# A change to a kernel

A Trainium2 kernel in raw Bass. Each change is traced through the code before it is run; then its result is given, and at the end why.

## The inputs

From the reference program:

~~~python
D_MODEL = 1024
BATCH = 1
SEQ = 1024
DEPTH = 2
DEC_BATCH = 8
DEC_SEQ = 8
PAST_LEN = 8192
PAGE_SIZE = 128
HEAD_DIM = 64
A_WIDTH = D_MODEL // 4
B_WIDTH = D_MODEL // 2
C_WIDTH = D_MODEL - A_WIDTH - B_WIDTH
A_HEADS = A_WIDTH // HEAD_DIM
B_HEADS = B_WIDTH // HEAD_DIM
B_KV_HEADS = B_HEADS // 2
C_HEADS = C_WIDTH // HEAD_DIM
MIX_WIDTH = A_WIDTH + B_WIDTH + C_WIDTH
IDX_HEADS = 8
IDX_DIM = 64
TOPK_MAX = 256
Q_BLOCK = 128
ROT_DIM = HEAD_DIM // 4
ROPE_THETA = 500000.0
MLSTM_CHUNK = 64
DECAY_LORA = 64
AAA_LORA = 64
GATE_LORA = 128
RWKV_LN_EPS = 64e-5
NORM_EPS = 1e-6
D_FF = ((8 * D_MODEL + 767) // 768) * 256
A_SPLITS = (A_WIDTH, A_WIDTH, A_WIDTH, A_WIDTH, 2 * A_HEADS)
B_SPLITS = (B_WIDTH, B_KV_HEADS * HEAD_DIM, B_KV_HEADS * HEAD_DIM,
            IDX_HEADS * IDX_DIM, IDX_DIM, IDX_HEADS)
C_SPLITS = (C_WIDTH, C_WIDTH, C_WIDTH, DECAY_LORA, AAA_LORA, GATE_LORA)
A_PROJ = sum(A_SPLITS)
B_PROJ = sum(B_SPLITS)
C_PROJ = sum(C_SPLITS)
~~~

The reference program's inputs, by name, type and shape:

~~~text
x_prompt: float32 [1, 1024, 1024]
x_sample: float32 [8, 8, 1024]
cache_k: float32 [2, 640, 128, 4, 64]
cache_v: float32 [2, 640, 128, 4, 64]
cache_idx_k: float32 [2, 640, 128, 64]
state_mlstm_C: float32 [2, 8, 4, 64, 64]
state_mlstm_n: float32 [2, 8, 4, 64]
state_mlstm_m: float32 [2, 8, 4]
state_rwkv_shift: float32 [2, 8, 1024]
state_rwkv_S: float32 [2, 8, 4, 64, 64]
page_table: int32 [8, 64]
norm_mix: float32 [2, 1024]
w_in: float32 [2, 1024, 3664]
mlstm_gate_b: float32 [2, 8]
mlstm_norm: float32 [2, 256]
rwkv_mu: float32 [2, 1024]
rwkv_w0: float32 [2, 256]
rwkv_w2: float32 [2, 64, 256]
rwkv_a0: float32 [2, 256]
rwkv_a2: float32 [2, 64, 256]
rwkv_g2: float32 [2, 128, 256]
rwkv_k_k: float32 [2, 256]
rwkv_k_a: float32 [2, 256]
rwkv_r_k: float32 [2, 4, 64]
rwkv_ln_w: float32 [2, 256]
rwkv_ln_b: float32 [2, 256]
w_out: float32 [2, 1024, 1024]
norm_ffn: float32 [2, 1024]
w_gate: float32 [2, 1024, 2816]
w_up: float32 [2, 1024, 2816]
w_down: float32 [2, 2816, 1024]
norm_final: float32 [1024]
~~~

## The kernel

This version passes the check below. Parts that the changes do not touch are left out, as marked.

~~~python
from contextlib import ExitStack
import math
import numpy as np
import concourse.bass as bass
from concourse import mybir
F32 = mybir.dt.float32
U32 = mybir.dt.uint32
I32 = mybir.dt.int32
ALU = mybir.AluOpType
ACT = mybir.ActivationFunctionType
AX = mybir.AxisListType.X
P = 128
# ... lines 13 to 16 left out
DB = 8
DT = 8
NS = DB * DT
# ... lines 20 to 31 left out
TOPK = 256
PAGE = 128
NPAGES = 64
PAST = NPAGES * PAGE
HALF = PAST // 2
# ... lines 37 to 53 left out
class Stage:
# ... lines 55 to 60 left out
    def sb(self, name, shape, dt=F32):
        return self.ctx.enter_context(self.nc.sbuf_tensor(name, shape, dt, allow_name_mangling=True))
    def ps(self, name, shape):
        return self.ctx.enter_context(self.nc.psum_tensor(name, shape, F32, allow_name_mangling=True))
    def sem(self, name):
        s = self.nc.alloc_semaphore(name=f"{name}_{self.nc.next_id()}")
        self.sems.append(s)
        return s
# ... lines 69 to 78 left out
    def __init__(self, eng, sem, base=0):
        self.eng, self.sem, self.base, self.n = eng, sem, base, 0
# ... lines 81 to 89 left out
def all_rows(ap, n=P):
    return ap.partition_broadcast(n)
# ... lines 92 to 105 left out
def stage_project(nc, l, io, sc, const):
    NCH = len(PROJ_CHUNKS)
    NPLAIN, NROT, NTURNED = 5, 2, 11
    with Stage(nc) as st:
# ... lines 110 to 123 left out
        pt = [st.ps(f"pt{i}", [P, 4, P]) for i in range(2)]
        g_loaded, sumsq, root, normed, xT_psum, xT_ready, chunk_done, chunk_out, chain_s, rotated, turned, turned_out, t_stored = (st.sem(n) for n in (
# ... lines 126 to 128 left out
        x_loaded, c_loaded, stored = ([st.sem(f"{n}{b}") for b in range(2)] for n in ("x_loaded", "cs_loaded", "stored"))
        with nc.Block() as block:
# ... lines 131 to 256 left out
            def _(pe):
                ident = const["ident"][:, :]
# ... lines 259 to 300 left out
        with nc.Block() as block:
            @block.sync
            def _(sp):
# ... lines 304 to 308 left out
                for name, k in (("k", "k"), ("v", "v"), ("idx_k", "ik")):
                    flat = "o b t h d -> (o b t) (h d)" if name != "idx_k" else "o b t d -> (o b t) d"
# ... lines 311 to 317 left out
def stage_mlstm(nc, l, io, sc, const):
    H1 = HD + 1
    CHAINED = 21
    def group(seqs, W, tiles, row0, tag):
        G, L = seqs, W // seqs
        with Stage(nc) as st:
# ... lines 324 to 339 left out
            r = st.sb("rows", [AH, 4, W])
# ... lines 341 to 345 left out
            qk = st.sb("qkT", [HD, 8, W])
# ... lines 347 to 364 left out
            pS = st.ps("p_scores", [P, 512])
# ... lines 366 to 369 left out
            ident = const["ident"]
            loaded = st.sem("loaded")
# ... lines 372 to 414 left out
            T = min(tiles, 4)
            def body(i):
                S_ = st.sem
# ... lines 418 to 421 left out
                kw_r, st_p, chain_s, ms_r, rt_r, og_e, y_r = S_("kw_ready"), S_("state_psum"), S_("dve_chain"), S_("ms"), S_("root"), S_("og_exp"), S_("y_ready")
# ... lines 423 to 432 left out
                with nc.Block() as block:
# ... lines 434 to 527 left out
                    def _(dve):
                        def tile(t, b_):
# ... lines 530 to 552 left out
                            for bb in range(G):
                                s = slice(bb * L, (bb + 1) * L)
                                dve.tensor_tensor_scan(b[:, s], const["ones"][0:AH, 0:L], fr[:, 3, s], 0.0, ALU.mult, ALU.add)
                                last = dve.tensor_tensor_scan(m[:, s], fr[:, 3, s], ir[:, s], mp[:, bb:bb + 1], ALU.add, ALU.max)
# ... lines 557 to 625 left out
            stored = st.sem("stored")
# ... lines 627 to 656 left out
def stage_rwkv(nc, l, io, sc, const):
    CHAINED = 30
    def group(seqs, W, tiles, row0, tag):
# ... lines 660 to 665 left out
        with Stage(nc) as st:
# ... lines 667 to 695 left out
            X = st.sb("X", [P, CH, W])
# ... lines 697 to 709 left out
            ident = const["ident"]
# ... lines 711 to 717 left out
            loaded = st.sem("loaded")
            zeroed = st.sem("zeroed")
# ... lines 720 to 757 left out
            T = min(tiles, 4)
            def body(i):
                S_ = st.sem
# ... lines 761 to 765 left out
                var_r, std_r, y_r, chain_s, msk_r = (S_(n) for n in ("var", "std", "y_ready", "dve_chain", "masked"))
# ... lines 767 to 1038 left out
            stored = st.sem("stored")
# ... lines 1040 to 1061 left out
def stage_prompt_dsa(nc, l, io, sc, const):
    STRUCK = -3e38
    ROUNDS = TOPK // 8
    with Stage(nc) as st:
# ... lines 1066 to 1072 left out
        acc = st.sb("score", [P, SEQ])
# ... lines 1074 to 1080 left out
        ps = [st.ps(f"ps{b}", [P, 2, 512]) for b in range(2)]
        pt = st.ps("pt", [P, 2, 4, P])
        po = [st.ps(f"po{b}", [P, 512]) for b in range(2)]
        ident = const["ident"]
        k_loaded, ik_loaded, v_loaded, idx_p, idx_r, idx_used, s_p, s_r, mx_r, p_r, pt_p, pt_r, o_p, o_r, chain_s = (st.sem(n) for n in (
            "k_loaded", "ik_loaded", "v_loaded", "idx_psum", "idx_relu", "idx_added", "s_psum", "s_ready", "max_ready", "p_ready", "pT_psum", "pT_ready", "o_psum", "o_ready", "dve_chain"))
        q_loaded, stored = ([st.sem(f"{n}{b}") for b in range(2)] for n in ("q_loaded", "stored"))
        def seen(i):
            N = (i + 1) * P
            return N, [(c, min(512, N - c)) for c in range(0, N, 512)]
        def flat(bank):
            return bank[:, :, :].rearrange("p a n -> p (a n)")
        with nc.Block() as block:
# ... lines 1094 to 1113 left out
            def _(pe):
# ... lines 1115 to 1127 left out
                def score(i, h):
# ... lines 1129 to 1164 left out
            def _(act):
                def relus(i):
                    N = seen(i)[0]
# ... lines 1168 to 1174 left out
                for i in range(NT):
                    N = seen(i)[0]
                    if i + 1 < NT:
                        relus(i + 1)
                    for h in range(BH):
# ... lines 1180 to 1183 left out
                        act.activation(pr[h % 2][:, 0:N], s[h % 2][:, 0:N], ACT.Exp, bias=mx[:, 1, h:h + 1], scale=HD ** -0.5,
                                       accum_out=mx[:, 2, h:h + 1]).then_inc(p_r, 1)
# ... lines 1186 to 1190 left out
            def _(dve):
# ... lines 1192 to 1208 left out
                def strike(i, n):
                    N = seen(i)[0]
# ... lines 1211 to 1213 left out
                def make_bias(i):
                    N = seen(i)[0]
# ... lines 1216 to 1220 left out
                def mask_and_max(i, h):
                    H, N = BH * i + h, seen(i)[0]
# ... lines 1223 to 1252 left out
OFFS = 16
# ... lines 1254 to 1257 left out
def stage_sample_index(nc, l, io, sc, const):
    table = io["cache_idx_k"].rearrange("l n (c o) d -> (l n c) (o d)", o=OFFS)
    RING = 8
# ... lines 1261 to 1263 left out
    with Stage(nc) as st:
# ... lines 1265 to 1275 left out
        rows = [st.sb(f"row{b}", [DT, 2, HALF]) for b in range(2)]
        pt = [st.ps(f"pt{b}", [P, 4, P]) for b in range(2)]
# ... lines 1278 to 1280 left out
        pf = st.sb("pages_f", [P, 2 * DB])
        ident = const["ident"]
        chain_s = st.sem("dve_chain")
        loaded = st.sem("loaded")
# ... lines 1285 to 1308 left out
                chain(dve.tensor_scalar(pf[:, :], pf[:, :], float(RUNS), const["lbase"][:, 0:1], ALU.mult, ALU.add))
                for j in range(2):
                    dve.tensor_scalar(const["runs"][:, :, j], pf[:, :], const["sub"][:, j:j + 1], None, ALU.add)
                chain(dve.tensor_scalar(const["lbase"][:, :], const["lbase"][:, :], float(io["cache_k"].shape[1] * RUNS), None, ALU.add))
        st.close_sems()
        with nc.Fori(0, DB - U + 1, U) as b:
            (idx_r, q_r, kt_p, kt_r, i_p, i_r, w_p, w_r) = (st.sem(n) for n in (
                "idx_ready", "q_ready", "kT_psum", "kT_ready", "idx_psum", "relu_ready", "sum_psum", "sum_ready"))
            got = [st.sem(f"got{n}") for n in range(RING)]
            stored = [st.sem(f"stored{n}") for n in range(2)]
            with nc.Block() as block:
                @block.gpsimd
                def _(pool):
                    pool.wait_ge(idx_r, 1)
                    for g in range(4 * U):
                        if g >= RING:
                            pool.wait_ge(kt_p, 2 * (g - RING) + 2)
                        pool.indirect_dma_start(ring[g % RING][:, :], None, table,
                                                bass.IndirectOffsetOnAxis(ap=idx[:, g // 4, g % 4:g % 4 + 1], axis=0)).then_inc(got[g % RING], 16)
                @block.sync
                def _(sp):
                    for u in range(U):
                        sp.wait_ge(w_r, STEPS * (u + 1))
                        for f in range(2):
                            sp.dma_start(sc["score"][bass.ds((b + u) * DT + f * NS, DT), :], rows[u % 2][:, f, :]).then_inc(stored[u % 2], 16)
                        sp.dma_start(sc["score_new"][bass.ds((b + u) * DT, DT), :], rown[u % 2][:, :]).then_inc(stored[u % 2], 16)
# ... lines 1335 to 1337 left out
                def _(pe):
                    def turn(M):
                        g = M // 2
                        if M % 2 == 0:
                            pe.wait_ge(got[g % RING], 16 * (g // RING + 1))
                        if M >= 2:
                            pe.wait_ge(kt_r, M - 1)
# ... lines 1345 to 1347 left out
                        ins.then_inc(kt_p, 1)
                    def score(u, s):
# ... lines 1350 to 1352 left out
                        if s == 0:
                            pe.wait_ge(q_r, u + 1)
                            ins = pe.matmul(pi[J % 2][0:HD, 0:NS], iq[u % 2][0:HD, 0, :, :].rearrange("p h t -> p (h t)"), ikn[:, :], start=True, stop=True)
                        else:
                            pe.wait_ge(kt_r, M + 1)
# ... lines 1358 to 1395 left out
                def _(dve):
                    def copy_kt(M):
                        dve.wait_ge(kt_p, M + 1)
# ... lines 1399 to 1401 left out
                        dve.tensor_copy(kt[M % 2][:, :, :], pt[M % 2][:, :, :]).then_inc(kt_r, 1)
# ... lines 1403 to 1415 left out
                    def lay_queries(u):
# ... lines 1417 to 1423 left out
                        dve.tensor_copy(pk[u % 2][:, :, :].rearrange("p a t -> p (a t)"), pka[:, bass.ds(b + u, 1), :].rearrange("p o t -> p (o t)")).then_inc(q_r, 1)
# ... lines 1425 to 1441 left out
def stage_sample_select(nc, l, io, sc, const):
    BITS = 31
    N = HALF + NS
    with Stage(nc) as st:
        s = st.sb("s", [P, N])
        hit = st.sb("hit", [P, N])
        eq = st.sb("eq", [P, N])
        ones = st.sb("ones_row", [P, HALF])
        bit = st.sb("bit", [P, BITS], I32)
        bit_f = st.sb("bit_value", [P, BITS])
        thr = st.sb("thr", [P, 1], I32)
        cand = st.sb("cand", [P, 1], I32)
        keep = st.sb("keep", [P, 1], I32)
        zero = st.sb("zero", [P, 1])
# ... lines 1456 to 1462 stand in the diff
            "loaded", "filled", "counted", "total", "final_counted", "final_total", "ranked", "rank_total", "ends_ready", "table_ready", "stored", "dve_chain"))
        pair, below = const["masks"][:, HALVES, :], const["masks"][:, SECOND_HALF, :]
        new_bias = const["new_bias"]
        with nc.Block() as block:
            @block.sync
            def _(sp):
                for q in range(4):
                    sp.dma_start(s[:, q * 1024:(q + 1) * 1024], sc["score"][:, q * 1024:(q + 1) * 1024]).then_inc(loaded, 16)
                sp.dma_start(bit[:, :], io["bits"]).then_inc(loaded, 16)
                sp.dma_start(bit_f[:, :], io["bit_values"]).then_inc(loaded, 16)
# ... lines 1473 to 1480 stand in the diff
                sp.wait_ge(stored, 64)
            @block.tensor
            def _(pe):
                for k in range(BITS + 1):
# ... lines 1485 to 1490 left out
                pe.matmul(pfin[:, 3:4], below, s[:, HALF - 1:HALF], start=True, stop=True)
                pe.matmul(pfin[:, 4:5], pair, s[:, HALF - 1:HALF], start=True, stop=True).then_inc(rank_p, 1)
            @block.vector
            def _(dve):
                chain = Chain(dve, chain_s)
                def count(k, value):
                    dve.tensor_scalar(hit[:, :], s[:, :], value, 0.0, ALU.is_ge, ALU.add, accum_out=cnt[:, k:k + 1]).then_inc(counted, 1)
# ... lines 1498 to 1503 stand in the diff
                count(0, zero[:, 0:1])
                chain(dve.tensor_scalar(thr[:, :], ptot[:, 0:1], TOPK - 0.5, -1.0, ALU.is_lt, ALU.mult))
                for k in range(BITS):
                    chain(dve.tensor_tensor(cand[:, :], thr[:, :], bit[:, k:k + 1], ALU.bitwise_xor))
                    count(k + 1, cand[:, :].bitcast(F32))
                    chain(dve.scalar_tensor_tensor(out=keep[:, :], in0=ptot[:, k + 1:k + 2], scalar=TOPK - 0.5, in1=bit_f[:, k:k + 1], op0=ALU.is_ge, op1=ALU.mult))
# ... lines 1510 to 1512 left out
                dve.tensor_scalar(eq[:, 0:HALF], s[:, 0:HALF], t, 0.0, ALU.is_equal, ALU.add, accum_out=fin[:, 1:2]).then_inc(fin_c, 1)
# ... lines 1514 to 1520 left out
                rank = s
                chain(dve.tensor_tensor_scan(rank[:, 0:HALF], ones[:, :], eq[:, 0:HALF], 0.0, ALU.mult, ALU.add))
                chain(dve.scalar_tensor_tensor(out=eq[:, 0:HALF], in0=rank[:, 0:HALF], scalar=lim[:, 1:2], in1=eq[:, 0:HALF], op0=ALU.is_le, op1=ALU.mult))
                chain(dve.tensor_tensor(eq[:, 0:HALF], eq[:, 0:HALF], hit[:, 0:HALF], ALU.add))
                dve.tensor_tensor_scan(rank[:, 0:HALF], ones[:, :], eq[:, 0:HALF], 0.0, ALU.mult, ALU.add).then_inc(ranked, 1)
                dve.wait_ge(ranked, 1)
                chain(dve.tensor_tensor_scan(rank[0:NS, n], ones[0:NS, 0:NS], eq[0:NS, n], 0.0, ALU.mult, ALU.add))
                chain(dve.scalar_tensor_tensor(out=eq[0:NS, n], in0=rank[0:NS, n], scalar=lim[0:NS, 2:3], in1=eq[0:NS, n], op0=ALU.is_le, op1=ALU.mult))
                chain(dve.tensor_tensor(eq[0:NS, n], eq[0:NS, n], hit[0:NS, n], ALU.add))
                dve.tensor_scalar(new_bias[:, 0:NS], eq[0:NS, n], -1.0, -NEG, ALU.add, ALU.mult)
# ... lines 1531 to 1541 stand in the diff
    KW = KVH * HD
# ... lines 1543 to 1570 stand in the diff
        kn = st.sb("k_new", [P, 2, NS])
        vn = st.sb("v_new", [NS, KW])
        qd = st.sb("q_diag", [P, 2, GQ * STEP])
        qf = st.sb("q_rows", [P, 2, R])
        pd = st.sb("p_diag", [P, 2, GQ * STEP])
        pn = st.sb("p_new", [NS, R])
        kt = [st.sb(f"kT{b}", [P, 2, TOPK]) for b in range(2)]
        bias = st.sb("bias", [P, NKEY])
        held = st.sb("held", [P, 1])
        S = [st.sb(f"S{b}", [P, NKEY]) for b in range(2)]
        mx = [st.sb(f"mx{b}", [P, 4]) for b in range(2)]
        om = st.sb("o_masked", [R, KVH, HD])
        osum = st.sb("o_sum", [R, HD])
# ... lines 1584 to 1597 stand in the diff
        n_q = lambda t, q: t[:, :, q * R:(q + 1) * R]
        diag = lambda t: t[:, :, :].rearrange("p a (q x) -> p a q x", x=STEP)
# ... lines 1600 to 1607 stand in the diff
                for g in range(QGROUPS):
                    sp.wait_ge(y_r, g + 1)
                    for q in range(GQ):
                        row = SEQ + g * GQ + q
                        sp.dma_start(sc["y"][row:row + 1, AW:AW + BW].rearrange("o (h d) -> (o h) d", d=HD), o[g % 2][q * BH:(q + 1) * BH, :]).then_inc(stored[g % 2], 16)
                for b in range(2):
# ... lines 1614 to 1647 stand in the diff
                    if n >= 2:
                        pe.wait_ge(kt_r, n - 1)
                    for f in range(2):
                        for a in range(2):
                            ins = pe.transpose(pt[n % 2][:, a, f * P:(f + 1) * P], kb[q][:, f, a * P:(a + 1) * P], ident[:, :])
                    ins.then_inc(kt_p, 1)
                def score(g, q):
                    n = g * GQ + q
                    pe.wait_ge(kt_r, n + 1)
                    for a in range(2):
                        ins = pe.matmul(pS[g % 2][:, 0:TOPK], n_q(qd, q)[:, a, :], kt[n % 2][:, a, :], start=(q == 0 and a == 0), stop=(q == GQ - 1 and a == 1))
                    ins.then_inc(qk, 1)
                def scores(g):
                    pe.wait_ge(q_r, g + 1)
                    if g:
                        pe.wait_ge(mx_r, g)
                    pe.matmul(pb[:, 0:NS + 1], masks[0:NS, ROWS_OF + g, :], const["new_bias"][:, :], start=True, stop=True).then_inc(bias_p, 1)
# ... lines 1665 to 1671 left out
                def values(g):
                    pe.wait_ge(e_r, g + 1)
                    if g:
                        pe.wait_ge(pd_r, g)
                    for f in range(2):
                        pe.transpose(pP[:, f, :], S[g % 2][:, f * P:(f + 1) * P], ident[:, :])
                    pe.transpose(pP[0:NS, 2, :], S[g % 2][:, TOPK:NKEY], ident[:, :]).then_inc(pT_p, 1)
                    pe.wait_ge(pd_r, g + 1)
                    if g:
                        pe.wait_ge(y_r, g)
                    out = pO[:, :, :].rearrange("r k d -> r (k d)")
                    for q in range(GQ):
                        pe.wait_ge(got_v[q], 32 * (g + 1))
                        for f in range(2):
# ... lines 1686 to 1691 stand in the diff
                    if g:
                        values(g - 1)
                values(QGROUPS - 1)
            @block.scalar
            def _(act):
                def turn_in(g, q):
                    n = g * GQ + q
                    act.wait_ge(kt_p, n + 1)
                    if n >= 2:
                        act.wait_ge(qk, n - 1)
                    act.activation(kt[n % 2][:, :, :], pt[n % 2][:, :, :], ACT.Copy).then_inc(kt_r, 1)
                def exps(g):
                    act.wait_ge(mx_r, g + 1)
                    act.activation(S[g % 2][:, :], S[g % 2][:, :], ACT.Exp, bias=mx[g % 2][:, 1:2], scale=HD ** -0.5, accum_out=mx[g % 2][:, 2:3]).then_inc(e_r, 1)
                for g in range(QGROUPS):
                    for q in range(GQ):
                        turn_in(g, q)
                        if g and q == 0:
                            exps(g - 1)
                exps(QGROUPS - 1)
# ... lines 1712 to 1753 stand in the diff
                    for e in range(2):
                        r = slice(HD * e, HD * e + HD)
                        for a in range(2):
                            src = qs[r, 2 * a:2 * a + 2, g * GQ:(g + 1) * GQ].rearrange("p j q -> p q j")
                            c = 4 * a + 2 * e
                            dve.tensor_copy(diag(qd)[r, a, :, c:c + 2], src)
                            ins = dve.tensor_copy(qf[r, a, :].rearrange("p (q h) -> p q h", h=BH)[:, :, c:c + 2], src)
                    ins.then_inc(q_r, 1)
                def mask_slots(g):
                    dve.wait_ge(bias_p, g + 1)
# ... lines 1764 to 1766 left out
                def mask_and_max(g):
                    dve.wait_ge(qk, (g + 1) * GQ)
                    if g >= 2:
                        dve.wait_ge(pT_p, g - 1)
                    chain(dve.tensor_tensor_reduce(S[g % 2][:, :], pS[g % 2][:, 0:NKEY], bias[:, :], 1.0, STRUCK_OUT, ALU.add, ALU.max, mx[g % 2][:, 0:1]))
                    dve.tensor_scalar(mx[g % 2][:, 1:2], mx[g % 2][:, 0:1], -HD ** -0.5, None, ALU.mult).then_inc(mx_r, 1)
                def place_probs(g):
                    dve.wait_ge(pT_p, g + 1)
                    if g:
                        dve.wait_ge(o_p, g)
                    dve.tensor_copy(diag(pd)[:, :, :, 0:BH], pP[:, 0:2, :].rearrange("p f (q h) -> p f q h", h=BH))
                    dve.tensor_copy(pn[:, :], pP[0:NS, 2, :]).then_inc(pd_r, 1)
                def finish(g):
                    b = g % 2
                    chain(dve.reciprocal(mx[b][:, 3:4], mx[b][:, 2:3]))
                    dve.wait_ge(o_p, g + 1)
                    chain(dve.tensor_tensor(om[:, :, :], pO[:, :, :], masks[:, KV_OF, 0:KVH].unsqueeze(2).to_broadcast([R, KVH, HD]), ALU.mult))
                    chain(dve.tensor_reduce(osum[:, :], om[:, :, :].rearrange("p k d -> p d k"), AX, ALU.add))
# ... lines 1785 to 1807 stand in the diff
                place_probs(QGROUPS - 1)
                finish(QGROUPS - 1)
def stage_mix_out(nc, l, io, sc, const, nT):
    with Stage(nc) as st:
# ... lines 1812 to 1820 left out
        pt = [st.ps(f"pt{i}", [P, 4, P]) for i in range(4)]
        w_loaded, g_loaded, yT_psum, yT_ready, mixed, x_new, sumsq, root, chain_s, normed, nT_psum, nT_ready = (st.sem(n) for n in (
            "w_loaded", "g_loaded", "yT_psum", "yT_ready", "mixed", "x_new", "sumsq", "root", "dve_chain", "normed", "nT_psum", "nT_ready"))
        y_loaded, x_loaded, stored = ([st.sem(f"{n}{b}") for b in range(2)] for n in ("y_loaded", "x_loaded", "stored"))
        with nc.Block() as block:
            @block.sync
            def _(sp):
# ... lines 1828 to 1843 left out
                sp.dma_start(g[:, :], all_rows(layer(io["norm_ffn"], l)[0, :])).then_inc(g_loaded, 16)
# ... lines 1845 to 1853 left out
            def _(pe):
                ident = const["ident"][:, :]
# ... lines 1856 to 1884 left out
            def _(act):
                def turn_in(t, b, first=False):
# ... lines 1887 to 1889 left out
                    act.activation(yT[b][:, 4:8, :], pt[1][:, :, :], ACT.Copy).then_inc(yT_ready, 1)
                def norm(t, b):
                    act.wait_ge(x_new, 2 * t)
                    act.activation(sq[:, :], x[b][:, :], ACT.Square, accum_out=stat[:, 0:1]).then_inc(sumsq, 1)
# ... lines 1894 to 1896 left out
                    act.activation(nT[:, 4:8, bass.ds((t - 1) * P, P)], pt[3][:, :, :], ACT.Copy).then_inc(nT_ready, 1)
# ... lines 1898 to 1905 left out
            def _(dve):
                def turn_in(t, b, first=False):
# ... lines 1908 to 1910 left out
                    dve.tensor_copy(yT[b][:, 0:4, :], pt[0][:, :, :]).then_inc(yT_ready, 1)
# ... lines 1912 to 1918 left out
                def turn_out(t):
                    dve.wait_ge(nT_psum, 2 * t - 1)
                    dve.tensor_copy(nT[:, 0:4, bass.ds((t - 1) * P, P)], pt[2][:, :, :]).then_inc(nT_ready, 1)
# ... lines 1922 to 1940 left out
def ffn_up(nc, l, io, sc, const, nT, w_down, wd_loaded):
    NC = len(FF_COLS)
    with Stage(nc) as st:
# ... lines 1944 to 1951 left out
        gate_done, up_done, exped, gate_out, used, chain_s = (st.sem(n) for n in (
            "gate_done", "up_done", "exped", "gate_out", "used", "dve_chain"))
        stored = [st.sem(f"stored{b}") for b in range(2)]
# ... lines 1955 to 2010 left out
def ffn_down(nc, l, io, sc, const, w, w_loaded):
    with Stage(nc) as st:
# ... lines 2013 to 2015 left out
        h_loaded, x_loaded, stored = ([st.sem(f"{n}{b}") for b in range(2)] for n in ("h_loaded", "x_loaded", "stored"))
# ... lines 2017 to 2019 left out
        with nc.Block() as block:
            @block.sync
            def _(sp):
                def load(t, b):
                    sp.dma_start(h[b][:, :, :], hT[:, :, bass.ds(t * P, P)]).then_inc(h_loaded[b], 16)
# ... lines 2025 to 2074 left out
def stage_final(nc, io, sc, const):
    with Stage(nc) as st:
# ... lines 2077 to 2080 left out
        def body(i, rows, out):
# ... lines 2082 to 2084 left out
            chain_s = st.sem("dve_chain")
            normed = st.sem("normed")
            stored = st.sem("stored")
            with nc.Block() as block:
                @block.sync
                def _(sp):
                    sp.dma_start(x[:, :], rows_at(sc["x"], i * P)).then_inc(x_loaded, 16)
                    sp.dma_start(g[:, :], all_rows(io["norm_final"])).then_inc(x_loaded, 16)
                    sp.wait_ge(normed, 1)
                    sp.dma_start(out, sq[0:rows, :]).then_inc(stored, 16)
                    sp.wait_ge(stored, 16)
                @block.scalar
                def _(act):
                    act.wait_ge(x_loaded, 32)
                    act.activation(sq[:, :], x[:, :], ACT.Square, accum_out=stat[:, 0:1]).then_inc(sumsq, 1)
# ... lines 2100 to 2112 left out
INPUTS = ['x_prompt', 'x_sample', 'cache_k', 'cache_v', 'cache_idx_k', 'state_mlstm_C', 'state_mlstm_n',
# ... lines 2114 to 2122 left out
def stage_start(nc, io, sc, const):
    with Stage(nc) as st:
        filled = st.sem("filled")
        laid = st.sem("laid")
        with nc.Block() as block:
            @block.vector
            def _(dve):
# ... lines 2130 to 2132 left out
                dve.memset(const["lbase"][:, :], 0.0).then_inc(filled, 1)
            @block.sync
            def _(sp):
                sp.dma_start(sc["x"][0:SEQ, :], io["x_prompt"].rearrange("b t n -> (b t) n")).then_inc(laid, 16)
                sp.dma_start(sc["x"][SEQ:SEQ + NS, :], io["x_sample"].rearrange("b t n -> (b t) n")).then_inc(laid, 16)
                sp.dma_start(const["ident"][:, :], io["ident"]).then_inc(laid, 16)
                sp.dma_start(const["masks"][:, :, :], io["masks"].rearrange("m p n -> p m n")).then_inc(laid, 16)
                sp.dma_start(const["sub"][:, :], io["sub"]).then_inc(laid, 16)
                sp.dma_start(const["slots"][:, :], io["slots"]).then_inc(laid, 16)
# ... lines 2142 to 2144 left out
def build(nc, io):
    sc = {}
    for name, shape in (("x", (ROWS, D)), ("pa", (ROWS, A_PROJ)), ("v", (ROWS, KVH * HD)), ("iw", (ROWS, IH)),
                        ("pc", (ROWS, C_PROJ)), ("prev", (ROWS + 1, C_PROJ)), ("k", (ROWS, KVH * HD)),
# ... lines 2149 to 2155 stand in the diff
    sc["ikT"] = sc["turned"][10]
    with ExitStack() as ctx:
        const = {}
        for name, shape in (("ident", [P, P]), ("eps", [P, 1]), ("ones", [P, P]), ("lneps", [P, 1]),
                            ("masks", [P, NMASK, P])):
            const[name] = ctx.enter_context(nc.sbuf_tensor("c_" + name, shape, F32))
        const["lbase"] = ctx.enter_context(nc.sbuf_tensor("c_lbase", [P, 1], F32))
# ... lines 2163 to 2165 left out
        const["slots"] = ctx.enter_context(nc.sbuf_tensor("c_slots", [P, NSLOT], F32))
# ... lines 2167 to 2182 left out
    return np.concatenate([np.cos(ang), np.sin(ang)], axis=1).astype(np.float32)
# ... lines 2184 to 2220 left out
HALVES = 26
SECOND_HALF = 27
ROWS_OF = 28
NMASK = ROWS_OF + QGROUPS
# ... lines 2225 to 2233 stand in the diff
    from concourse.bass_utils import run_bass_kernel_spmd as _run
    nc = _bacc.Bacc("TRN2", target_bir_lowering=False, num_devices=1)
    arrays, io = {}, {}
    host = {name: np.ascontiguousarray(inputs[name]) for name in INPUTS}
    host["rope"] = rope_table()
    host["ident"] = np.eye(P, dtype=np.float32)
    bits = 1 << np.arange(30, -1, -1)
# ... lines 2241 to 2247 stand in the diff
    host["pages"] = np.ascontiguousarray(np.broadcast_to(pages, (NPAGES // 2, 4, 2 * DB)).reshape(P, 2 * DB))
    host["sub"] = (np.arange(P)[:, None] % 4 + 4 * np.arange(2)[None, :]).astype(np.float32)
    for name, a in host.items():
        arrays["in_" + name] = a
        io[name] = nc.dram_tensor("in_" + name, a.shape, mybir.dt.from_np(a.dtype), kind="ExternalInput").ap()
    for name, shape in OUTPUTS:
        io[name] = nc.dram_tensor("out_" + name, shape, F32, kind="ExternalOutput").ap()
# ... lines 2255 to 2257 left out
~~~

## The check

Each version is built for the chip and then run in the instruction-level simulator with its race detector on. The run must end, and the outputs must be finite and agree with the reference within bounds. A version can fail by a data race, a semaphore race, a deadlock, NaN or inf, wrong values, a read of memory that it has not written, or a refusal by the build. The simulator fills memory that was never written with NaN and refuses most reads of bytes that still belong to an earlier tile. The race detector takes semaphore waits and drains, with what follows from them, as order. Queue order serves between TensorE's matmuls and transposes, except in the row-tile case below; on another engine it does not order a compute instruction's write after an earlier compute instruction's read, whatever the distance. It also counts as data races, when nothing orders them, two engines on one PSUM bank and 32-partition quadrant, reads included; two matmuls from different row tiles of one tiling mode into one bank and quadrant; and two Pool instructions in which different Q7 cores both read or both write the same 16 partitions, the cores being counted from each operand's start partition. A wait on an engine's compute instruction covers its earlier compute instructions. Most reads of SBUF or PSUM bytes last written under another tensor's name are refused, padding included.

## Change 1, to the kernel above

~~~diff
--- before.py
+++ after.py
@@ -1456,7 +1456,7 @@
         cnt = st.sb("counts", [P, BITS + 1])
         fin = st.sb("above_equal", [P, 2])
         lim = st.sb("limits", [P, 5])
-        ends = st.sb("page_ends", [P, NPAGES // 2])
+        ends = st.sb("page_ends", [P, NPAGES // 2 + 1])
         ptot = st.ps("total", [P, 512])
         pfin = st.ps("final", [P, 8])
         loaded, filled, counted, total, fin_c, fin_p, ranked, rank_p, ends_r, table_r, stored, chain_s = (st.sem(n) for n in (
@@ -1473,8 +1473,8 @@
                 sp.dma_start(s[0:NS, HALF:], sc["score_new"]).then_inc(loaded, 16)
                 ranks = sc["ranks"].rearrange("(q f g) k -> f q (g k)", f=2, g=NPAGES // 2)
                 sp.wait_ge(ends_r, 1)
-                for f in range(2):
-                    sp.dma_start(sc["page_counts"][:, f * NPAGES // 2:(f + 1) * NPAGES // 2], ends[f * NS:(f + 1) * NS, :]).then_inc(stored, 16)
+                sp.dma_start(sc["page_counts"][:, 0:NPAGES // 2 + 1], ends[0:NS, :]).then_inc(stored, 16)
+                sp.dma_start(sc["page_counts"][:, NPAGES // 2 + 1:], ends[NS:P, 1:]).then_inc(stored, 16)
                 sp.wait_ge(table_r, 1)
                 for f in range(2):
                     sp.dma_start(ranks[f], eq[f * NS:(f + 1) * NS, 0:HALF]).then_inc(stored, 16)
@@ -1498,6 +1498,7 @@
                     dve.wait_ge(total, k + 1)
                 dve.memset(ones[:, :], 1.0)
                 dve.memset(zero[:, :], 0.0)
+                dve.memset(ends[:, 0:1], 0.0)
                 dve.memset(s[NS:P, HALF:], STRUCK_OUT)
                 dve.wait_ge(loaded, 112)
                 chain(dve.tensor_tensor(s[0:NS, HALF:], s[0:NS, HALF:], const["masks"][0:NS, CAUSAL_QK8, 0:NS], ALU.add))
@@ -1531,11 +1532,11 @@
                 dve.wait_ge(rank_p, 1)
                 dve.tensor_copy(new_bias[:, NS:NS + 1], pfin[0:NS, 4:5])
                 chain(dve.tensor_copy(lim[:, 3:4], pfin[:, 3:4]))
-                dve.tensor_scalar(ends[:, :], rank[:, 0:HALF].rearrange("p (g k) -> p g k", k=PAGE)[:, :, PAGE - 1], lim[:, 3:4], None, ALU.add).then_inc(ends_r, 1)
-                dve.scalar_tensor_tensor(out=eq[:, 0:HALF], in0=rank[:, 0:HALF], scalar=lim[:, 3:4], in1=eq[:, 0:HALF], op0=ALU.add, op1=ALU.mult).then_inc(table_r, 1)
+                dve.tensor_scalar(ends[:, 1:], rank[:, 0:HALF].rearrange("p (g k) -> p g k", k=PAGE)[:, :, PAGE - 1], lim[:, 3:4], None, ALU.add).then_inc(ends_r, 1)
+                dve.tensor_scalar(eq[:, 0:HALF], rank[:, 0:HALF], lim[:, 3:4], None, ALU.add).then_inc(table_r, 1)
 GQ = 16
 QGROUPS = NS // GQ
-NSLOT = 4 + TOPK + 2 * NS
+NSLOT = 2 + TOPK
 def stage_sample_attend(nc, l, io, sc, const):
     tk = io["cache_k"].rearrange("l n s h d -> (l n s) (h d)")
     tv = io["cache_v"].rearrange("l n s h d -> (l n s) (h d)")
@@ -1543,28 +1544,25 @@
     R = GQ * BH
     NKEY = TOPK + NS
     STEP = R + BH
-    CH2 = 2
-    NCHUNK = 2 * QGROUPS
+    NB = 4
+    BATCHES = NS // NB
     slots = const["slots"]
-    r_col, r1_col = slots[:, 0:2], slots[:, 2:4]
-    slot_row = slots[:, 4:4 + TOPK]
-    query_row = slots[:, 4 + TOPK:NSLOT].rearrange("p (g f q) -> p g f q", g=QGROUPS, f=2)
+    r1_col = slots[:, 0:2]
+    slot_row = slots[:, 2:2 + TOPK]
     with Stage(nc) as st:
-        ends = st.sb("page_counts", [P, NS, NPAGES])
-        picked = st.sb("page_picked", [P, NS, NPAGES])
-        pt_i = st.sb("page_table_i", [P, DB, NPAGES], I32)
-        pt_f = st.sb("page_code", [P, DB, NPAGES])
-        dpt = st.sb("page_steps", [P, DB, DT, NPAGES])
-        code = st.sb("slot_code", [P, QGROUPS, 2, GQ])
-        code_i = st.sb("slot_code_i", [P, QGROUPS, 2, GQ], I32)
-        page_i = st.sb("slot_page", [P, QGROUPS, 2, GQ], I32)
-        phys_i = st.sb("slot_phys", [P, QGROUPS, 2, GQ], I32)
-        base = st.sb("slot_base", [P, QGROUPS, 2, GQ])
-        r_idx = st.sb("rank_idx", [P, QGROUPS, 2, GQ], U32)
-        off = st.sb("slot_offset", [P, QGROUPS, 2, GQ])
-        k_idx = st.sb("kv_idx", [P, QGROUPS, 2, GQ], U32)
+        rk = st.sb("page_ranks", [NPAGES, NS, PAGE])
+        cn = st.sb("page_counts", [NS, NPAGES + 1])
+        cT = st.sb("counts_by_page", [NPAGES, 2, NS])
+        pg_i = st.sb("page_i", [NPAGES, DB], I32)
+        part_i = st.sb("page_parts_i", [NPAGES, 2, DB], I32)
+        part = st.sb("page_parts", [NPAGES, DB, 2])
+        past = [st.sb(f"past{b}", [NPAGES, TOPK]) for b in range(2)]
+        pick = [st.sb(f"page_of_slot{b}", [NPAGES, TOPK]) for b in range(2)]
+        seen = st.sb("seen", [P, PAGE])
+        off = st.sb("slot_offset", [P, NS, 2])
+        phys = st.sb("slot_page", [P, NB, 2])
+        k_idx = st.sb("kv_idx", [P, NS, 2], U32)
         lrow = st.sb("layer_row", [P, 1])
-        found = [st.sb(f"rank_rows{b}", [P, GQ, PAGE]) for b in range(CH2)]
         kb = [st.sb(f"k_sel{n}", [P, 2, KW]) for n in range(GQ)]
         vb = [st.sb(f"v_sel{n}", [P, 2, KW]) for n in range(GQ)]
         qs = st.sb("q_all", [P, 4, NS])
@@ -1584,14 +1582,15 @@
         o = [st.sb(f"o{b}", [R, HD]) for b in range(2)]
         pt = [st.ps(f"pt{b}", [P, 2, TOPK]) for b in range(2)]
         pS = [st.ps(f"pS{b}", [P, 512]) for b in range(2)]
+        pf = st.ps("p_found", [P, 2, 2, PAGE])
         pb = st.ps("p_bias", [P, 512])
         pP = st.ps("p_probT", [P, 3, P])
         pO = st.ps("p_out", [R, KVH, HD])
+        p_phys = pb[:, 256:512].rearrange("p (q f n) -> p q f n", f=2, n=2)
         ident, masks = const["ident"], const["masks"]
-        (loaded, t_loaded, zeroed, r_ready, off_r, k_ready, bias_p, q_r, kt_p, kt_r, qk, mx_r, e_r, pT_p, pd_r, v_used, o_p, y_r, chain_s) = (st.sem(n) for n in (
-            "loaded", "table_loaded", "zeroed", "rank_idx_ready", "offset_ready", "kv_idx_ready", "bias_psum", "q_ready", "kT_psum", "kT_ready", "k_used",
+        (loaded, t_loaded, zeroed, turned_c, parted, pick_r, found_p, found_u, k_ready, bias_p, q_r, kt_p, kt_r, qk, mx_r, e_r, pT_p, pd_r, v_used, o_p, y_r, chain_s) = (st.sem(n) for n in (
+            "loaded", "table_loaded", "zeroed", "counts_turned", "parted", "pick_ready", "found_psum", "found_used", "kv_idx_ready", "bias_psum", "q_ready", "kT_psum", "kT_ready", "k_used",
             "mx_ready", "exp_ready", "pT_psum", "p_diag_ready", "v_used", "o_psum", "y_ready", "dve_chain"))
-        got_r = [st.sem(f"got_ranks{b}") for b in range(CH2)]
         got_k = [st.sem(f"got_k{n}") for n in range(GQ)]
         got_v = [st.sem(f"got_v{n}") for n in range(GQ)]
         stored = [st.sem(f"stored{b}") for b in range(2)]
@@ -1600,8 +1599,11 @@
         with nc.Block() as block:
             @block.sync
             def _(sp):
-                sp.dma_start(ends[:, :, :].rearrange("p q g -> p (q g)"), all_rows(sc["page_counts"].rearrange("q g -> (q g)"))).then_inc(t_loaded, 16)
-                sp.dma_start(pt_i[:, :, :].rearrange("p b g -> p (b g)"), all_rows(io["page_table"].rearrange("b g -> (b g)"))).then_inc(t_loaded, 16)
+                sp.dma_start(cn[:, :], sc["page_counts"]).then_inc(t_loaded, 16)
+                sp.dma_start(pg_i[:, :], io["page_cols"]).then_inc(t_loaded, 16)
+                for n in range(2):
+                    h = NS // 2
+                    sp.dma_start(rk[:, n * h:(n + 1) * h, :], sc["ranks"].rearrange("(q g) k -> g q k", g=NPAGES)[:, n * h:(n + 1) * h, :]).then_inc(t_loaded, 16)
                 sp.dma_start(kn[:, :, :], sc["kT"][:, :, SEQ:SEQ + NS].rearrange("a p n -> p a n")).then_inc(loaded, 16)
                 sp.dma_start(qs[:, :, :], sc["qT"][:, :, SEQ:SEQ + NS].rearrange("a p n -> p a n")).then_inc(loaded, 16)
                 sp.dma_start(vn[:, :], sc["v"][SEQ:SEQ + NS, :]).then_inc(loaded, 16)
@@ -1614,34 +1616,30 @@
                     sp.wait_ge(stored[b], 16 * GQ * QGROUPS // 2)
             @block.gpsimd
             def _(pool):
-                def rank_rows(c):
-                    g, f = c // 2, c % 2
-                    if c >= CH2:
-                        pool.wait_ge(off_r, c - CH2 + 1)
-                    for q in range(GQ):
-                        pool.indirect_dma_start(found[c % CH2][:, q, :], None, sc["ranks"],
-                                                bass.IndirectOffsetOnAxis(ap=r_idx[:, g, f, q:q + 1], axis=0)).then_inc(got_r[c % CH2], 16)
                 def rows_of(g, table, tiles, got, freed):
                     for q in range(GQ):
+                        n = g * GQ + q
+                        if q % NB == 0:
+                            pool.wait_ge(k_ready, n // NB + 1)
                         if g:
                             pool.wait_ge(freed, (g - 1) * GQ + q + 1)
                         for f in range(2):
                             pool.indirect_dma_start(tiles[q][:, f, :], None, table,
-                                                    bass.IndirectOffsetOnAxis(ap=k_idx[:, g, f, q:q + 1], axis=0)).then_inc(got[q], 16)
-                pool.wait_ge(r_ready, 1)
-                rank_rows(0)
-                rank_rows(1)
+                                                    bass.IndirectOffsetOnAxis(ap=k_idx[:, n, f:f + 1], axis=0)).then_inc(got[q], 16)
                 for g in range(QGROUPS):
-                    if g + 1 < QGROUPS:
-                        rank_rows(2 * g + 2)
-                        rank_rows(2 * g + 3)
-                    pool.wait_ge(k_ready, g + 1)
                     rows_of(g, tk, kb, got_k, kt_p)
-                    if g:
-                        rows_of(g - 1, tv, vb, got_v, v_used)
-                rows_of(QGROUPS - 1, tv, vb, got_v, v_used)
+                    rows_of(g, tv, vb, got_v, v_used)
             @block.tensor
             def _(pe):
+                def find(n):
+                    pe.wait_ge(pick_r, n + 1)
+                    if n >= 2:
+                        pe.wait_ge(found_u, n - 1)
+                    for f in range(2):
+                        s = pick[n % 2][:, f * P:(f + 1) * P]
+                        pe.matmul(pf[:, n % 2, f, :], s, rk[:, n, :], start=True, stop=True)
+                        ins = pe.matmul(p_phys[:, n, f, :], s, part[:, n // DT, :], start=True, stop=True)
+                    ins.then_inc(found_p, 1)
                 def turn(g, q):
                     n = g * GQ + q
                     pe.wait_ge(got_k[q], 32 * (g + 1))
@@ -1686,6 +1684,13 @@
                             ins = pe.matmul(out, n_q(pd, q)[:, f, :], vb[q][:, f, :], start=(q == 0 and f == 0), stop=False)
                         ins.then_inc(v_used, 1)
                     pe.matmul(out, pn[:, :], vn[:, :], start=False, stop=True).then_inc(o_p, 1)
+                pe.wait_ge(t_loaded, 64)
+                for n in range(2):
+                    ins = pe.transpose(pP[0:NPAGES, n, 0:NS], cn[:, n:n + NPAGES], ident[0:NS, 0:NS])
+                ins.then_inc(turned_c, 1)
+                pe.wait_ge(parted, 1)
+                for n in range(NS):
+                    find(n)
                 pe.wait_ge(loaded, 48)
                 for g in range(QGROUPS):
                     scores(g)
@@ -1712,42 +1717,36 @@
             @block.vector
             def _(dve):
                 chain = Chain(dve, chain_s)
-                def find_pages():
-                    dve.wait_ge(t_loaded, 32)
-                    chain(dve.tensor_copy(pt_f[:, :, :], pt_i[:, :, :]))
-                    chain(dve.scalar_tensor_tensor(out=pt_f[:, :, :], in0=pt_f[:, :, :], scalar=float(NPAGES), in1=slot_row[:, 0:NPAGES].unsqueeze(1).to_broadcast([P, DB, NPAGES]),
-                                                   op0=ALU.mult, op1=ALU.add))
-                    dve.memset(dpt[:, :, :, NPAGES - 1], 0.0)
-                    every = [P, DB, DT, NPAGES - 1]
-                    chain(dve.tensor_tensor(dpt[:, :, :, 0:NPAGES - 1], pt_f[:, :, 1:NPAGES].unsqueeze(2).to_broadcast(every),
-                                            pt_f[:, :, 0:NPAGES - 1].unsqueeze(2).to_broadcast(every), ALU.subtract))
+                def page_parts():
+                    dve.wait_ge(t_loaded, 64)
+                    dve.tensor_scalar(part_i[:, 0, :], pg_i[:, :], 5, None, ALU.logical_shift_right)
+                    chain(dve.tensor_scalar(part_i[:, 1, :], pg_i[:, :], 31, None, ALU.bitwise_and))
+                    for n in range(2):
+                        dve.tensor_copy(part[:, :, n], part_i[:, n, :])
+                    rows = float(io["cache_k"].shape[1] * PAGE)
+                    dve.tensor_scalar(lrow[:, :], const["lbase"][:, :], float(OFFS), -rows, ALU.mult, ALU.add)
+                    dve.wait_ge(turned_c, 1)
+                    dve.tensor_copy(cT[:, :, :], pP[0:NPAGES, 0:2, 0:NS]).then_inc(parted, 1)
+                    dve.wait_ge(parted, 1)
+                def pick_pages(n):
+                    if n >= 2:
+                        dve.wait_ge(found_p, n - 1)
+                    chain(dve.tensor_scalar(past[n % 2][:, :], slot_row[0:NPAGES, :], cT[:, 0, n:n + 1], None, ALU.is_ge))
+                    dve.scalar_tensor_tensor(out=pick[n % 2][:, :], in0=slot_row[0:NPAGES, :], scalar=cT[:, 1, n:n + 1], in1=past[n % 2][:, :], op0=ALU.is_lt, op1=ALU.mult).then_inc(pick_r, 1)
+                def find_offsets(n):
+                    dve.wait_ge(found_p, n + 1)
                     for f in range(2):
-                        chain(dve.scalar_tensor_tensor(out=picked[:, :, :].rearrange("p q g -> p (q g)"), in0=ends[:, :, :].rearrange("p q g -> p (q g)"),
-                                                       scalar=r_col[:, f:f + 1], in1=dpt[:, :, :, :].rearrange("p b t g -> p (b t g)"), op0=ALU.is_le, op1=ALU.mult))
-                        chain(dve.tensor_reduce(code[:, :, f, :], picked[:, :, :].rearrange("p (g q) n -> p g q n", q=GQ), AX, ALU.add))
-                    first = pt_f[:, :, 0].rearrange("p (g b) -> p g b", b=GQ // DT)
-                    for f in range(2):
-                        last = dve.tensor_tensor(code[:, :, f, :].rearrange("p g (b t) -> p g b t", t=DT), code[:, :, f, :].rearrange("p g (b t) -> p g b t", t=DT),
-                                                 first.unsqueeze(3).to_broadcast([P, QGROUPS, GQ // DT, DT]), ALU.add)
-                    chain(last)
-                    flat = lambda t: t[:, :, :, :].rearrange("p g f q -> p (g f q)")
-                    chain(dve.tensor_copy(flat(code_i), flat(code)))
-                    dve.tensor_scalar(flat(page_i), flat(code_i), NPAGES - 1, None, ALU.bitwise_and)
-                    dve.tensor_scalar(flat(phys_i), flat(code_i), 6, None, ALU.logical_shift_right)
-                    rows = float(io["cache_k"].shape[1] * PAGE)
-                    chain(dve.tensor_scalar(lrow[:, :], const["lbase"][:, :], float(OFFS), -rows, ALU.mult, ALU.add))
-                    dve.tensor_tensor(flat(r_idx), flat(page_i), slots[:, 4 + TOPK:NSLOT], ALU.add).then_inc(r_ready, 1)
-                    chain(dve.tensor_scalar(flat(base), flat(phys_i), float(PAGE), lrow[:, 0:1], ALU.mult, ALU.add))
-                def find_offsets(c):
-                    g, f = c // 2, c % 2
-                    dve.wait_ge(got_r[c % CH2], 16 * GQ * (c // CH2 + 1))
-                    t = found[c % CH2]
-                    chain(dve.scalar_tensor_tensor(out=t[:, :, :], in0=t[:, :, :], scalar=r1_col[:, f:f + 1], in1=slot_row[:, 0:PAGE].unsqueeze(1).to_broadcast([P, GQ, PAGE]),
-                                                   op0=ALU.is_equal, op1=ALU.mult))
-                    dve.tensor_reduce(off[:, g, f, :], t[:, :, :], AX, ALU.add).then_inc(off_r, 1)
-                    if f:
-                        dve.wait_ge(off_r, c + 1)
-                        dve.tensor_tensor(k_idx[:, g, :, :], base[:, g, :, :], off[:, g, :, :], ALU.add).then_inc(k_ready, 1)
+                        ins = dve.tensor_scalar(seen[:, :], pf[:, n % 2, f, :], r1_col[:, f:f + 1], 0.0, ALU.is_lt, ALU.add, accum_out=off[:, n, f:f + 1])
+                        if f == 0:
+                            chain(ins)
+                    ins.then_inc(found_u, 1)
+                    dve.wait_ge(found_u, n + 1)
+                def place_rows(b):
+                    q = slice(b * NB, (b + 1) * NB)
+                    chain(dve.tensor_scalar(phys[:, :, :], p_phys[:, q, :, 0], 32.0, None, ALU.mult))
+                    chain(dve.tensor_tensor(phys[:, :, :], phys[:, :, :], p_phys[:, q, :, 1], ALU.add))
+                    chain(dve.scalar_tensor_tensor(out=phys[:, :, :], in0=phys[:, :, :], scalar=float(PAGE), in1=off[:, q, :], op0=ALU.mult, op1=ALU.add))
+                    dve.tensor_scalar(k_idx[:, q, :], phys[:, :, :], lrow[:, 0:1], None, ALU.add).then_inc(k_ready, 1)
                 def place_queries(g):
                     if g:
                         dve.wait_ge(qk, g * GQ)
@@ -1785,23 +1784,27 @@
                     if g >= 2:
                         dve.wait_ge(stored[b], 16 * GQ * (g // 2))
                     dve.tensor_scalar(o[b][:, :], osum[:, :], mx[b][:, 3:4], None, ALU.mult).then_inc(y_r, 1)
-                find_pages()
                 dve.memset(qd[:, :, :], 0.0)
                 dve.memset(qf[:, :, :], 0.0)
                 dve.memset(pd[:, :, :], 0.0).then_inc(zeroed, 1)
                 dve.wait_ge(zeroed, 1)
-                dve.wait_ge(loaded, 48)
-                place_queries(0)
-                for c in range(4):
-                    find_offsets(c)
+                page_parts()
+                pick_pages(0)
+                pick_pages(1)
+                for n in range(NS):
+                    find_offsets(n)
+                    if n + 2 < NS:
+                        pick_pages(n + 2)
+                    if n % NB == NB - 1:
+                        place_rows(n // NB)
+                    if n == GQ:
+                        dve.wait_ge(loaded, 48)
+                        place_queries(0)
                 for g in range(QGROUPS):
                     mask_slots(g)
                     mask_and_max(g)
                     if g + 1 < QGROUPS:
                         place_queries(g + 1)
-                    if g + 2 < QGROUPS:
-                        find_offsets(2 * g + 4)
-                        find_offsets(2 * g + 5)
                     if g:
                         place_probs(g - 1)
                         finish(g - 1)
@@ -2149,7 +2152,7 @@
                         ("ik", (ROWS, HD)), ("turned", (11, P, ROWS)),
                         ("y", (ROWS, D)),
                         ("nT", (P, KT, ROWS)), ("hT", (FT, P, ROWS)),
-                        ("score", (P, HALF)), ("score_new", (NS, NS)), ("ranks", (NS * NPAGES, PAGE)), ("page_counts", (NS, NPAGES))):
+                        ("score", (P, HALF)), ("score_new", (NS, NS)), ("ranks", (NS * NPAGES, PAGE)), ("page_counts", (NS, NPAGES + 1))):
         sc[name] = nc.dram_tensor("scratch_" + name, shape, F32).ap()
     for name, rows in (("qT", slice(0, 4)), ("kT", slice(4, 6)), ("iqT", slice(6, 10))):
         sc[name] = sc["turned"][rows]
@@ -2225,9 +2228,7 @@
 def slot_table():
     p = np.arange(P)[:, None]
     n = np.arange(TOPK)[None, :]
-    query = np.broadcast_to(np.arange(NS).reshape(QGROUPS, 1, GQ) * NPAGES, (QGROUPS, 2, GQ)).reshape(1, 2 * NS)
-    parts = [p, p + P, p + 1, p + P + 1]
-    parts += [np.broadcast_to(v, (P, v.shape[1])) for v in (n, query)]
+    parts = [p + 1, p + P + 1, np.broadcast_to(n, (P, TOPK))]
     return np.ascontiguousarray(np.concatenate(parts, axis=1).astype(np.float32))
 def kernel(**inputs):
     import concourse.bacc as _bacc
@@ -2241,7 +2242,7 @@
     host["bits"] = np.ascontiguousarray(np.broadcast_to(bits, (P, 31)).astype(np.int32))
     host["bit_values"] = host["bits"].astype(np.float32)
     host["slots"] = slot_table()
-    host["page_table"] = np.ascontiguousarray(inputs["page_table"])
+    host["page_cols"] = np.ascontiguousarray(np.asarray(inputs["page_table"]).T)
     host["zeros"] = np.zeros((P - NS, D), np.float32)
     host["masks"] = mask_tables()
     pages = np.asarray(inputs["page_table"]).reshape(DB, 2, NPAGES // 2).transpose(2, 0, 1).reshape(NPAGES // 2, 1, 2 * DB)
~~~

### Trace

1. Hunks in order.
- `ends` grows to [128, 33].
- The `page_counts` stores become columns 0:33 from `ends[0:NS, :]` and 33:65 from `ends[NS:P, 1:]`.
- New `memset(ends[:, 0:1], 0.0)`.
- `ends[:, 1:]` takes the page ends; `eq` takes rank + `lim[:, 3:4]` without the mask.
- `NSLOT` = 258.
- Attend buffers: `rk`, `cn`, `cT`, `pg_i`, `part_i`, `part`, `past`, `pick`, `seen`, `off`, `phys`, `k_idx`; NB = 4.
- PSUM `pf` [128,2,2,128]; view `p_phys` = `pb[:, 256:512]`; semaphores `turned_c`, `parted`, `pick_r`, `found_p`, `found_u`; `r_ready`, `off_r`, `got_r` go.
- Four loads on `t_loaded`.
- Pool: `rank_rows` removed, `k_ready` waited per batch, K then V per group.
- PE: `find`, two transposes into `pP`, 64 `find` calls.
- DVE: `page_parts`, `pick_pages`, `find_offsets`, `place_rows`, new main loop.
- Scratch `page_counts` (64, 65); `slot_table`; input `page_cols`.

2. Select stage. The memset of `ends[:, 0:1]` precedes the instruction that raises `ends_r`, and a wait on an engine's compute instruction covers its earlier compute instructions. The stores are [64,33] and [64,32], together all 65 columns. `stored` gets 2 + 2 DMAs = 64, matching `sp.wait_ge(stored, 64)`. `rank` is ordered by `wait_ge(ranked, 1)` and `lim[:, 3:4]` by the chain, as the code prints them. Closed.

3. PSUM space. `pt` 2 × 2048 B, `pS` 2 × 2048 B, `pf` 2·2·128·4 = 2048 B, `pb` 2048 B, `pP` 3·128·4 = 1536 B, `pO` 4·64·4 = 1024 B. Total 8192 + 2048 + 2048 + 1536 + 1024 = 14848 B of 16384 B; eight tensors, eight banks if each is padded. It fits. `pf` is allocated after four whole banks, so it is bank 4 entire: both slots `pf[:, 0]` (bytes 0 to 1023) and `pf[:, 1]` (bytes 1024 to 2047) lie in one bank. `pb` is the next bank entire. SBUF: `rk` is 64·128·4 = 32 KiB per partition, against removed `ends`, `picked`, `dpt` (16 KiB each) and `found` (2 × 8 KiB); usage shrinks.

4. Loads and transposes. `t_loaded` receives 16 × 4 = 64; PE and DVE both wait for 64, the full count. `cn[:, n:n + 64]` for n = 0, 1 reaches column 64 of 65, and each [64,64] transpose lands in `pP[0:64, n, 0:64]`. The DVE copy into `cT` follows `wait_ge(turned_c, 1)`. Does PE touch `pP` again early? Its next writes follow `pe.wait_ge(parted, 1)`. Closed.

5. `page_parts`. The shift and the `bitwise_and` go int32 to int32; the chain after the second covers both before the copies to `part`. `part`, `lrow` and `cT` are all covered by `then_inc(parted, 1)` and `dve.wait_ge(parted, 1)`. The body of `Chain` is left out; its use as increment-then-wait is read from its call sites only.

6. Trip n = 0 and n = 1. DVE runs `pick_pages(0)` and `pick_pages(1)`: `pick_r` = 1, then 2. PE `find(0)` waits `pick_r >= 1`, writes `pf[:, 0, f, :]` and `p_phys[:, 0, f, :]`, raises `found_p` to 1. PE `find(1)` waits `pick_r >= 2`, already met or about to be, and skips the `found_u` wait because it stands under `if n >= 2`. It writes `pf[:, 1, f, :]` on all 128 partitions. DVE `find_offsets(0)` waits only `found_p >= 1` and reads `pf[:, 0, 0, :]` and `pf[:, 0, 1, :]` on all 128 partitions.

7. Is the DVE read of slot 0 ordered against the PE write of slot 1? For PE first, DVE would need `found_p >= 2`; it waits for 1. For DVE first, PE would need `found_u >= 1`; `find(1)` has no such wait, and `pick_r >= 2` was raised before `find_offsets(0)` was issued. No line orders them. The bytes are disjoint, but by step 3 the bank is the same and all four quadrants are shared. The Trainium skill, page "PSUM — Partial Sum Buffer", states that two engines on one bank and quadrant collide even at disjoint columns, and the check counts this as a data race.

8. Middle trip n = 30. `find(31)` waits `pick_r >= 32` and `found_u >= 30`. `pick_r` = 32 comes from `pick_pages(31)`, issued after `find_offsets(29)` and before `find_offsets(30)`. `found_u` = 30 is the end of `find_offsets(29)`. So `find(31)` writing `pf[:, 1]` is released just as `find_offsets(30)` reads `pf[:, 0]`. The address-level reuse is guarded (`found_u >= n - 1` frees slot n % 2), the bank is not. Last trip: `find(63)` waits `found_u >= 62` and overlaps `find_offsets(62)` likewise.

9. The `pb` bank. `place_rows(0)` is issued after `find_offsets(3)` and `pick_pages(5)`; it reads `p_phys[:, 0:4, :, 0]` and `[..., 1]`. `find(4)` needs `pick_r >= 5`, `found_u >= 3`; `find(5)` needs `pick_r >= 6`, `found_u >= 4`. All are met before `place_rows(0)` starts, so PE writes `p_phys[:, 4]` and `[:, 5]` in the bank DVE is reading. A second bank conflict, met at n = 3.

10. `scores(0)`. It waits `q_r >= 1`, raised at n = 16, and writes `pb[:, 0:65]` after `find(63)`. `place_rows(15)` reads the same bank after `find_offsets(63)`; no printed wait orders the two. A third conflict, later. The `start=True` flags clear only written-bits, so the stored page parts survive.

11. DVE neighbours. `past[n % 2]` is rewritten in `pick_pages(n + 2)` after `found_p >= n + 1`, which follows `pick_r >= n + 1`; the same wait frees `pick[n % 2]`. `seen` is written twice per trip, separated by the chain and by `wait_ge(found_u, n + 1)`. `phys` is read by the last instruction of `place_rows(b)`, and the next `find_offsets` chain covers it before the rewrite. All three close.

12. Deadlock. The find loop depends on no Pool progress: `k_ready` reaches 16 without it. Pool order K(0), V(0), K(1), V(1): K(1) waits `kt_p` 1..16 from group 0 turns; V(1) waits `v_used` 1..16 from `values(0)`, which PE issues after the group 1 work, whose K rows were already issued. K(2) follows V(1), and `values(0)` needs nothing from K(2). The body of `scores` is partly left out; the printed lines show no cycle.

13. Values. `pick[g, s]` = 1 where count[g] <= s < count[g+1]; the matmul returns that page's running ranks, and counting entries below s + 1 gives the offset of the key of rank s + 1. `r1_col` holds p + 1 and p + 129, matching. `p_phys` is 64·2·2 = 256 columns. Page = 32·high + low. The arithmetic is consistent.

14. Weighing. Space, shapes and counts close, so the build is expected to accept the kernel and the select stage to run clean. The first fault is the unordered pair of step 7, PE `find(1)` against DVE `find_offsets(0)` on the single bank of `pf`; it is a missing order, present on every schedule and repeated each trip. The `pb` conflicts of steps 9 and 10 come after it. The forecast is a data race by PSUM bank conflict.

Verdict before the run: it fails with a data race (chance of passing: 4 in 100).

### Result

The version failed with a data race.

~~~text
PsumBankConflict: PSUM bank conflict (core 0): DVE READ(p_found_11177) and the earlier PE WRITE(p_found_11177) both use PSUM bank 4, partitions 0-31, and nothing orders them: the earlier instruction is PE instruction #4008 and engine DVE is only synchronized with PE instructions through #4005.
Prior Instruction I-12229 :  PE Matmult out=[dt.float32@p_found_11177_set+384:[[512, 128], [1, 128]]] in=[dt.float32@page_ranks_11107_set+128:[[8192, 64], [1, 128]], dt.float32@page_of_slot1_11116_set+128:[[256, 64], [1, 128]]] start_tensor_calc=True stop_tensor_calc=True tile_size=(64, 128) tile_position=(0, 0) 
Current Instruction I-13642 : DVE TensorScalarPtr wait:S[found_psum_11187]>=1 out=[dt.float32@seen_11117_set:[[128, 128], [1, 128]], dt.float32@slot_offset_11118_set:[[128, 128], [1, 1]]] in=[dt.float32@p_found_11177_set:[[512, 128], [1, 128]], dt.float32@c_slots_set:[[258, 128], [1, 1]], 0] op0=AluOpType.is_lt reverse0=False op1=AluOpType.add reverse1=False apply_transpose=False is_tensor_scalar_addr=False is_scalar_tensor_tensor=False is_tensor_tensor_scan=False negate_second_output=False  update:S[dve_chain_11202]++1
~~~

## Trying a fix

Step 7 found this fault: `find(1)`, PE #4008, writes `pf` slot 1 in bank 4 while `find_offsets(0)` reads slot 0, and DVE is synchronized only through #4005. Steps 9 and 10 name the same slip in `pb`. PE must wait for `found_u` on every trip and for `k_ready` at batch boundaries.

~~~diff
--- before.py
+++ after.py
@@ -1634,6 +1634,8 @@
                 def find(n):
                     pe.wait_ge(pick_r, n + 1)
-                    if n >= 2:
-                        pe.wait_ge(found_u, n - 1)
+                    if n:
+                        pe.wait_ge(found_u, n)
+                    if n and n % NB == 0:
+                        pe.wait_ge(k_ready, n // NB)
                     for f in range(2):
                         s = pick[n % 2][:, f * P:(f + 1) * P]
@@ -1692,4 +1694,5 @@
                 for n in range(NS):
                     find(n)
+                pe.wait_ge(k_ready, BATCHES)
                 pe.wait_ge(loaded, 48)
                 for g in range(QGROUPS):
~~~

`find(n)` now starts after `find_offsets(n - 1)` has read `pf`, and `find(4)`, `find(8)` and so on start after `place_rows` has read `pb`. The wait for `k_ready` at 16 orders `scores(0)` after the last batch. No cycle arises: `place_rows(b)` needs finds only through 4b + 3, and `pick_pages(n)` is issued before `find_offsets(n - 1)`. PSUM space is unchanged. What remains is a hidden fault in left-out lines or in values. Chance of passing: 85 in 100.

The patched version passed the check.

The run confirms that ordering both banks clears the check; it tests neither the `pf` waits nor the `k_ready` waits alone, and the patched version was not run on a chip. The patch cures the fault. "PE must wait for `found_u` on every trip" is false: `if n:` exempts `find(0)`, which has no earlier reader. Given up is the overlap of `find(n)` with `find_offsets(n - 1)`, for which the second slot of `pf` was there.

## Why change 1 failed

The rule stands in the check's text and the Trainium skill, page "PSUM — Partial Sum Buffer": two engines on one bank and quadrant must be ordered, even at disjoint columns. Before the change this search used no PSUM: ranks came by DMA into `found`. `pb` held only the bias, and `pe.wait_ge(mx_r, g)` kept its next write behind DVE's reads.

By that page a chip is harmed where the accesses overlap: `PSUM_COLLISION`, status 1004, wrong reads (not run).

The trace in hindsight. Step 7 decided it, resting on step 3, which placed both slots of `pf` in one bank, and on step 6, which paired `find(1)` with `find_offsets(0)`. These steps hold.

The failing run stopped before the `pb` conflicts of steps 9 and 10, so no run showed them. The patched version orders those pairs too and passed, which does not prove that each wait was needed. Steps 2, 5 and 11 rested on the left-out body of `Chain`, step 12 on the partly left-out `scores`. The pass bears out their outcomes, and the page and offset arithmetic of step 13, which the patch leaves as it was.

To carry over. When a change double-buffers a PSUM tensor between two engines, add up its bytes per partition: slots inside one 2 KiB bank on the same quadrants need waits that order the engines per bank, not per slot. The same check applies to a new view into spare columns of a bank already in use.
